# Three-layer network: attention, pooling, convolution, gated recurrence and MLPs

A Trainium2 kernel in raw Bass, and a series of changes to it. Each change is traced through the code, then its result is given.

The kernel runs a residual network of three mixing blocks and three MLPs over 256 tokens plus 16 meta tokens, split across hand-written instruction streams for each engine. Weight slabs pass through a ring of `R = 4` buffers: ScalarE writes the high part `whi`, VectorE (DVE) the remainder `wlo`, and the PE multiplies both against split activations, counting `slab_used`. Results land in eight PSUM banks shared by projections, attention scores, transposes and statistics, and DVE or ScalarE copies them out, DVE counting `gemm_evac` as it takes each column. In the first block, one slot loop interleaves the forgetting attention, the stick-breaking attention (`sb_scores`, `sb_sums`, `sb_values`), pooling and the remaining projection columns. All order between engines comes from explicit semaphore counts, and banks are reused as soon as the awaited count says their reader has finished.

## The inputs

The reference program's inputs, by name, type and shape:

~~~text
x: float32 [1, 256, 1024]
meta_tokens: float32 [16, 1024]
norm1: float32 [1, 1024]
w_in: float32 [1, 1024, 2566]
forget_bias: float32 [1, 6]
pool_w: float32 [1, 4, 64, 64]
pool_scale: float32 [1, 256]
fox_out_gain: float32 [1, 384]
sb_out_gain: float32 [1, 384]
w_out: float32 [1, 1024, 1024]
norm2: float32 [1, 1024]
w_gate: float32 [1, 1024, 2816]
w_up: float32 [1, 1024, 2816]
w_down: float32 [1, 2816, 1024]
final_norm: float32 [1024]
mix_norm_2: float32 [2, 1024]
mlp_norm_2: float32 [2, 1024]
w_up_2: float32 [2, 1024, 4096]
w_down_2: float32 [2, 4096, 1024]
ab_w_in_2: float32 [1, 1024, 2560]
ab_conv_w_2: float32 [1, 31, 512]
ab_ln_g_2: float32 [1, 512]
ab_ln_b_2: float32 [1, 512]
ab_w_out_2: float32 [1, 1024, 1024]
c_w_in_2: float32 [1, 1024, 2048]
c_conv_w_2: float32 [1, 4, 1024]
c_conv_b_2: float32 [1, 1024]
c_w_r_2: float32 [1, 8, 128, 128]
c_b_r_2: float32 [1, 8, 128]
c_w_i_2: float32 [1, 8, 128, 128]
c_b_i_2: float32 [1, 8, 128]
c_lambda_2: float32 [1, 1024]
c_w_out_2: float32 [1, 1024, 1024]
final_norm_2: float32 [1024]
~~~

## The kernel

This version passes the check below. Parts that the changes do not touch are left out, as marked.

~~~python
from contextlib import ExitStack
import concourse.bass as bass
from concourse import mybir
F32 = mybir.dt.float32
F32R = mybir.dt.float32r
ALU = mybir.AluOpType
ACT = mybir.ActivationFunctionType
AX = mybir.AxisListType.X
P = 128
DM = 1024
KC = DM // P
SEQ = 256
NMETA = 16
T1 = NMETA + SEQ
EPS = 1e-6
BIG = 1.0e30
FOX_HEADS = SB_HEADS = 6
HD = 64
QSCALE = HD ** -0.5
POOL_W = 256
FOX_W = FOX_HEADS * HD
MOBA_HEADS = 8
CONV_T = 31
CONV_C = 4
SHIFTS = 4
CONV_Q = 8
CONV_X = SEQ + SHIFTS * (CONV_Q - 1)
LRU_T = 4
LRU_C = 8.0
FF1 = 2816 // P
FF2 = 4096 // P
R = 4
LOOKAHEAD = R - 1
FINAL_D = 5
FINAL_PAIRS = 3
WARM_UP = 16
PIECES = KC // 2
# ... lines 38 to 45 left out
NSLABS = MLP3 + 2 * FF2
EARLY = tuple(n + i for n in (IN1, MLP1, IN2, MLP2, IN3, MLP3) for i in range(2)) + (IN2 - 1, IN3 - 1)
QF, KF, VF, PU, QS, KS, VS = 0, 3, 6, 9, 11, 14, 17
def in1_scale(d):
    return QSCALE if QF <= d < KF or QS <= d < KS else 1.0
def in1_lo(d):
    return NMETA if QF < d < KF or QS <= d < KS else 0
IN1_ORDER = (QF, KF, VF, QF + 1, KF + 1, VF + 1, QF + 2, KF + 2, VF + 2, PU, PU + 1, QS, KS, KS + 1, VS, QS + 1, KS + 2,
             VS + 1, VS + 2, QS + 2)
FOX_READY = 7
ROW1_SLOT = 14
SB_SCORES, SB_SUMS, SB_VALUES = {8: 0, 11: 1, 14: 2}, {10: 0, 13: 1, 16: 2}, {13: 0, 15: 1, 18: 2}
SB_LN, SB_SP, SB_HI, SB_W = SB_SCORES, {9: 0, 12: 1, 15: 2}, {9: 0, 12: 1, 15: 2}, {11: 0, 14: 1, 17: 2}
FOX_COPY, FOX_STAT, FOX_NORM = {7: 0, 11: 1, 15: 2}, {8: 0, 12: 1, 16: 2}, {10: 0, 13: 1, 17: 2}
SB_COPY, SB_STAT, SB_NORM = {14: 0, 16: 1, 18: 2}, {15: 0, 17: 1, 19: 2}, {17: 0, 19: 1, 20: 2}
IN2_FIRST = (0, 4, 2, 6, 1, 5, 3, 7, 8, 12, 16)
GLU_ORDER = (0, 2, 1, 3)
IN2_STEP = {1: 9, 2: 13, 3: 17, 4: 10, 6: 14, 7: 18, 8: 11, 10: 15, 11: 19}
OUT2 = IN2 + 20
PAIR_CHUNK = (0, 1, 2, 7)
CONV_CHUNK = 3
CAT2_STEP = {12: 0, 13: 1, 15: 2, 16: 3, 17: 4}
OUT2_STEP = {13: 0, 14: 1, 16: 2, 17: 3, 18: 4}
OUT2_ORDER = (4, 5, 6, 0, 1, 2, 3, 7)
LN_MEAN_STEP, LN_VAR_STEP = 9, 10
# ... lines 71 to 79 left out
(F_MIX1, F_CAT2, F_CONV, F_LRU) = range(4)
(N_NORM1, N_NORM2, N_MIX0, N_MLP0, N_MIXC, N_MLPC, N_FINAL) = range(7)
RS0 = (0, 1, 2, 4, 5, 6, 7)
PAR = (("norm1", KC), ("norm2", KC), ("final_norm", KC), ("mix_norm_2", 2 * KC), ("mlp_norm_2", 2 * KC),
       ("final_norm_2", KC), ("c_conv_b_2", KC), ("c_b_r_2", KC), ("c_b_i_2", KC), ("c_lambda_2", KC),
       ("pool_scale", 2), ("fox_out_gain", 3), ("sb_out_gain", 3), ("ab_ln_g_2", CONV_C), ("ab_ln_b_2", CONV_C),
       ("c_conv_w_2", LRU_T * KC))
COL = {name: sum(n for _, n in PAR[:i]) for i, (name, _) in enumerate(PAR)}
PAR_N = sum(n for _, n in PAR)
G_PROD = PAR_N
GAIN = {N_NORM1: COL["norm1"], N_NORM2: COL["norm2"], N_MIX0: G_PROD, N_MLP0: COL["mlp_norm_2"],
        N_MIXC: COL["mix_norm_2"] + KC, N_MLPC: COL["mlp_norm_2"] + KC, N_FINAL: COL["final_norm_2"]}
SBQ = (0, 112, 240)
SBC = (0, 256, 400)
SBN = (256, 144, 16)
SBW = 416
FOX_S, MOBA_S = FOX_HEADS, MOBA_HEADS
FOX_U, MOBA_U = 2 * FOX_S, 2 * MOBA_S
FL_P = HD + FOX_HEADS
FOX_N = (NMETA + P, NMETA + SEQ)
FOX_TILES = ((P, NMETA), (P, P, NMETA))
MOBA_N = (P, 2 * P)
MOBA_TILES = ((P,), (P, P))
def build(nc, slabs, xT, par_in, fbias_in, poolw_in, gatew_in, convw_in, out):
    with ExitStack() as ctx:
        def sb(name, shape, dt=F32):
            return ctx.enter_context(nc.sbuf_tensor(name, shape, dt))
        def sem(name):
            return ctx.enter_context(nc.semaphore(name))
        bank = [ctx.enter_context(nc.psum_tensor(f"bank{i}", [P, 512], F32)) for i in range(8)]
# ... lines 110 to 113 left out
        def half(b, j):
            return b[:, SEQ * (j % 2):SEQ * (j % 2) + SEQ]
        def slot_bank(u):
            return acc_bank[3] if u % 2 else gemm_bank[0]
        def col_bank(i):
            return aux_bank if i == 2 else gemm_bank[i % 2]
        def in1_bank(i):
            return acc_bank[0] if i == 3 else col_bank(i)
# ... lines 122 to 210 left out
        sb_stat, sb_std = sem("sb_stat"), sem("sb_std")
        r_masked, w_ready, sbo_ready, sbo_copied = sem("r_masked"), sem("w_ready"), sem("sbo_ready"), sem("sbo_copied")
        pool_d, pool_mixed = sem("pool_d"), sem("pool_mixed")
        hsq, hstat, hstd = sem("hsq"), sem("hstat"), sem("hstd")
        glu, z_pad, convw_loaded = sem("glu"), sem("z_pad"), sem("convw_loaded")
        z_shifted = [sem(f"z_shifted{i}") for i in range(CONV_C)]
        conv_summed, conv = sem("conv_summed"), sem("conv")
        ln_mean, ln_dev, ln_sq, ln_var = sem("ln_mean"), sem("ln_dev"), sem("ln_sq"), sem("ln_var")
        ln_std, ln_norm = sem("ln_std"), sem("ln_norm")
        gatew_loaded = sem("gatew_loaded")
        lam_ln, lam_ready, tap0 = sem("lam_ln"), sem("lam_ready"), sem("tap0")
        lru_sum, lru_gate, lru_exp, lru_aa, lru_m2 = sem("lru_sum"), sem("lru_gate"), sem("lru_exp"), sem("lru_aa"), sem("lru_m2")
        lru_root, lru_gelu, lru_ix, pad0 = sem("lru_root"), sem("lru_gelu"), sem("lru_ix"), sem("pad0")
        dve_chain, act_chain, pool_chain = sem("dve_chain"), sem("act_chain"), sem("pool_chain")
        scaled, fin_ready, stored = sem("scaled"), sem("fin_ready"), sem("stored")
        gatew = vtok[:, :, :].rearrange("p a b -> p (a b)")[:, 0:2 * DM].rearrange("p (g c t) -> p g c t", g=2, c=KC)
        flat = proj[:, :, :].rearrange("p c t -> p (c t)")
        sb_bank = (aux_bank, gemm_bank[1])
        sbo_bank = (half(gemm_bank[0], 0), half(gemm_bank[0], 1), half(aux_bank, 0))
        sbs_bank = (half(gemm_bank[0], 0), half(gemm_bank[0], 1), half(aux_bank, 1))
        consts_done = 13
        def hid_buf(f, last):
            return 2 if f == last else f % 2
        def row_operand(s, k):
            if s == A_LRU and k < 2:
                return hidhi[:, k, :], hidlo[:, k, :]
            return ahi[:, k, NMETA:], alo[:, k, NMETA:]
# ... lines 238 to 258 left out
        def _(pool):
            n = [0]
            def step(ins):
                n[0] += 1
                ins.then_inc(pool_chain, 1)
                pool.wait_ge(pool_chain, n[0])
            def select(buf, op, fill, base, pattern, cm):
                pool.affine_select(out=buf, in_=buf, compare_op=op, fill=fill, base=base,
                                   pattern=pattern, channel_multiplier=cm).then_inc(consts, 1)
            def pair_sums(i, lo=NMETA, n=KC // 2):
                for j in range(n):
                    pool.wait_ge(sq_ready, KC * i + 2 * j + 2)
                    a, b = sq[:, 2 * j, lo:], sq[:, 2 * j + 1, lo:]
                    pool.tensor_tensor(t8[:, j, :] if i == N_MIX0 else a, a, b, ALU.add).then_inc(sum_ready, 1)
            pool.memset(ones[:, :], 1.0).then_inc(consts, 1)
            pool.memset(eps[:, :], EPS).then_inc(consts, 1)
            pool.memset(eps2[:, :], EPS * EPS).then_inc(consts, 1)
# ... lines 276 to 296 left out
            step(pool.memset(zpad[:, :, CONV_T - 1 + SEQ:], 0.0))
            pool.memset(zpad[:, :, 0:CONV_T - 1], 0.0).then_inc(consts, 1)
            pool.wait_ge(gemm_evac, E_IN1 + 2 + IN1_ORDER.index(PU + 1))
            u_ = proj[:, PU:PU + 2, :]
            step(pool.tensor_tensor(win[:, :, 1:], u_[:, :, 1:], u_[:, :, 0:T1 - 1], ALU.add))
            step(pool.tensor_tensor(win2[:, :, 3:], win[:, :, 3:], win[:, :, 1:T1 - 2], ALU.add))
            step(pool.tensor_tensor(win[:, 1, 7:], win2[:, 1, 7:], win2[:, 1, 3:T1 - 4], ALU.add))
            pool.tensor_tensor(win2[:, 1, 15:], win[:, 1, 15:], win[:, 1, 7:T1 - 8], ALU.add).then_inc(pool_d, 1)
            pair_sums(N_NORM2)
            for k in range(CONV_C):
                pool.dma_start(convw[:, k, :, :, :], convw_in[:, k, :, :, :]).then_inc(convw_loaded, 16)
            pair_sums(N_MIX0)
            for i in range(CONV_C):
                k = GLU_ORDER[i]
                pool.wait_ge(glu, i + 1)
                pool.tensor_tensor(zpad[:, k, CONV_T - 1:CONV_T - 1 + SEQ], proj[:, k, NMETA:], sq[:, k, NMETA:], ALU.mult)\
                    .then_inc(z_pad, 1)
                pool.wait_ge(z_pad, i + 1)
                for s in range(SHIFTS):
                    for g in range(4):
                        pool.dma_start(zsh[32 * s:32 * s + 32, k, g, :], zpad[32 * g:32 * g + 32, k, s:s + CONV_X])\
                            .then_inc(z_shifted[i], 16)
            pool.wait_ge(o_ready, FOX_S + MOBA_S)
            for g in range(2):
# ... lines 321 to 326 left out
            for j in range(KC):
                pool.wait_ge(lru_exp, j + 1)
                pool.tensor_tensor(sq[:, j, NMETA:], proj[:, 8 + j, NMETA:], proj[:, 8 + j, NMETA:], ALU.mult).then_inc(lru_aa, 1)
            pair_sums(N_MLPC)
            pair_sums(N_FINAL, n=FINAL_PAIRS)
        @block.scalar
        def _(act):
            chain = [0]
            def link(ins):
                chain[0] += 1
                ins.then_inc(act_chain, 1)
                act.wait_ge(act_chain, chain[0])
            act.dma_start(par[:, 0:PAR_N], par_in).then_inc(par_loaded, 16)
            for c in range(2, KC, 2):
                act.dma_start(h[:, c:c + 2, :], xT[:, c:c + 2, :]).then_inc(x_loaded[c // 2], 16)
            act.dma_start(fbias[:, :], fbias_in).then_inc(small_loaded, 16)
            act.dma_start(poolw[:, :, :], poolw_in).then_inc(small_loaded, 16)
            def split(n, q=0):
                act.wait_ge(raw_loaded[n % R], 16 * (n // R + (1 if n % R >= 2 else 0) + q))
                if n >= R:
                    act.wait_ge(slab_used, n + R * q - R + 1)
                act.activation(whi[:, n % R, :, :], raw[:, n % R, :, :], ACT.Copy).then_inc(hi_done, 1)
            def split_ahead(n, q=0):
                if n not in EARLY and n + LOOKAHEAD < NSLABS:
                    split(n + LOOKAHEAD, q)
            def split_early(n):
                if n - 1 in EARLY:
                    split(n - 1 + LOOKAHEAD)
                split(n + LOOKAHEAD)
                split(n + 1 + LOOKAHEAD)
            def residual_hi(i, lo=NMETA):
                for k in range(KC):
                    act.wait_ge(h_ready, KC * (i - 1) + k + 1)
                    if i < N_FINAL:
                        g = GAIN[i] + k
                        act.activation(ahi[:, k, lo:], h[:, k, lo:], ACT.Copy, scale=par[:, g:g + 1]).then_inc(ahi_ready, 1)
                    else:
                        act.activation(sq[:, k, lo:], h[:, k, lo:], ACT.Square).then_inc(sq_ready, 1)
            def squares(lo=NMETA):
                for k in range(0, KC, 2):
                    act.activation(sq[:, k:k + 2, lo:], h[:, k:k + 2, lo:], ACT.Square).then_inc(sq_ready, 2)
            def exp_ln_tables():
                act.add_instruction(mybir.InstLoadActFuncSet(name=nc.get_next_instruction_name(), act_func_set_id=6))
            def inverse_root(dst, tmp, src, n, least=eps):
                link(act.activation(tmp, src, ACT.Ln, bias=least[:, 0:1], scale=1.0 / n))
                return act.activation(dst, tmp, ACT.Exp, scale=-0.5)
            def norm_factor(i, src, lo=NMETA):
                act.wait_ge(stat_ready, i + 1)
                inverse_root(rstd[:, lo:], std[:, lo:], src, DM).then_inc(rstd_ready, 1)
            def operand_hi(s, f, k):
                act.wait_ge(af_ready, KC * f + k + 1)
                act.activation(row_operand(s, k)[0], af[:, k, :], ACT.Copy).then_inc(ahi_ready, 1)
            def values(i, dst, bank):
                act.wait_ge(vT, i + 1)
                act.activation(vtok[:, 0:2, dst:dst + P], bank[:, 0:2 * P].rearrange("p (a b) -> p a b", a=2), ACT.Copy)
                act.activation(vtok[0:NMETA, 2, dst:dst + P], bank[0:NMETA, 2 * P:3 * P], ACT.Copy).then_inc(v_ready, 1)
# ... lines 383 to 393 left out
            def transposed(s, s0, copies):
                act.wait_ge(pT, s + 1)
                if s >= 1:
                    act.wait_ge(o_ready, s0 + s)
                copies(s % 2).then_inc(pT_copied, 1)
# ... lines 399 to 405 left out
            def moba_copies(t):
                full = P * (t + 1)
                return act.activation(probT[:, :, 0:full], stat_bank[:, :].rearrange("p (a b) -> p a b", a=2)[:, :, 0:full],
                                      ACT.Copy)
# ... lines 410 to 499 left out
            norm_factor(N_NORM2, stat_bank[:, 0:SEQ])
            def swiglu(f, n, q=0, row=True):
                split_ahead(n, 3 * q)
                act.wait_ge(gemm_evac, E_MLP1 + 2 * f + 1 + 8 * q)
# ... lines 504 to 527 left out
            for i in range(len(IN2_FIRST)):
                split_ahead(IN2 + i)
                if i in (1, 3, 5, 7):
                    k = GLU_ORDER[i // 2]
                    act.wait_ge(gemm_evac, E_IN2 + i + 1)
                    act.activation(sq[:, k, NMETA:], proj[:, 4 + k, NMETA:], ACT.Sigmoid).then_inc(glu, 1)
            exp_ln_tables()
            n = IN2 + len(IN2_FIRST)
            for u in range(MOBA_U + 3):
# ... lines 537 to 542 left out
                if u % 2 == 0:
                    if 1 <= u // 2 <= MOBA_S:
                        transposed(u // 2 - 1, FOX_S, moba_copies)
                    if u % 4 == 0 and u < MOBA_U:
                        pair = u // 4
                        act.wait_ge(vT, 7 + pair)
                        act.activation(vtok[:, 0:2, P * pair:P * pair + P],
                                       acc_bank[2][:, 0:2 * P].rearrange("p (g d) -> p g d", g=2), ACT.Copy).then_inc(v_ready, 1)
                    if u // 2 < MOBA_S:
                        probabilities(u // 2, FOX_S, MOBA_N)
                if u >= 6 and u % 4 == 2:
                    pair = u // 4 - 1
                    act.wait_ge(o_ready, FOX_S + 2 * pair + 2)
                    act.activation(af[:, PAIR_CHUNK[pair], :], aux_bank[:, 0:SEQ], ACT.Copy).then_inc(af_ready, 1)
                if 2 <= u <= 2 * CONV_C and u % 2 == 0:
                    i = u // 2 - 1
                    act.wait_ge(conv_summed, i + 1)
                    act.activation(cv[:, GLU_ORDER[i], :], half(acc_bank[3], i), ACT.Copy).then_inc(conv, 1)
                if u == LN_MEAN_STEP:
                    for k in range(CONV_C):
                        act.wait_ge(ln_dev, k + 1)
                        act.activation(sq[:, k, NMETA:], cv[:, k, :], ACT.Square).then_inc(ln_sq, 1)
                if u == LN_VAR_STEP:
                    act.wait_ge(ln_var, 1)
                    inverse_root(r1[:, :], std[:, NMETA:], half(acc_bank[3], 1), CONV_C * P).then_inc(ln_std, 1)
                if u == MOBA_U:
                    for k in range(CONV_C):
# ... lines 570 to 585 left out
            norm_factor(N_MLP0, stat_bank[:, 0:SEQ])
            def squared_relu(f, n, e0, q=0, row=True):
                split_ahead(n, q)
                act.wait_ge(gemm_evac, e0 + f + 1 + 2 * q)
# ... lines 590 to 610 left out
            def gates(k):
                act.wait_ge(lru_sum, k + 1)
                for g, (dst, name) in enumerate(((sq[:, k, NMETA:], "c_b_r_2"), (y[:, k, :], "c_b_i_2"))):
                    b = COL[name] + k
                    act.activation(dst, half(acc_bank[k % 4], g), ACT.Sigmoid, bias=par[:, b:b + 1]).then_inc(lru_gate, 1)
                if k == 0:
                    act.wait_ge(lam_ready, 1)
                act.wait_ge(lru_gate, 2 * k + 1)
                act.activation(t8[:, k, :], sq[:, k, NMETA:], ACT.Tanh, scale=lam[:, 3, k:k + 1])
            def gelus(j0, j1):
                act.wait_ge(gemm_evac, E_IN3 + KC + j1)
                act.activation(proj[:, j0:j1, NMETA:], proj[:, j0:j1, NMETA:], ACT.Gelu_apprx_tanh).then_inc(lru_gelu, j1 - j0)
# ... lines 623 to 663 left out
        def _(dve):
            chain = [0]
            def link(ins):
                chain[0] += 1
                ins.then_inc(dve_chain, 1)
                dve.wait_ge(dve_chain, chain[0])
            def split(n, q=0):
                dve.wait_ge(hi_done, n + 1 + R * q)
                dve.tensor_tensor(wlo[:, n % R, :, :], raw[:, n % R, :, :], whi[:, n % R, :, :].bitcast(F32),
                                  ALU.subtract).then_inc(lo_done, 1)
            def split_ahead(n, q=0):
                if n not in EARLY and n + LOOKAHEAD < NSLABS:
                    split(n + LOOKAHEAD, q)
            def split_early(n):
                if n - 1 in EARLY:
                    split(n - 1 + LOOKAHEAD)
                split(n + LOOKAHEAD)
                split(n + 1 + LOOKAHEAD)
            def operand_lo(s, k):
                dve.wait_ge(ahi_ready, KC * s + k + 1)
                hi, lo = row_operand(s, k)
                dve.tensor_tensor(lo, af[:, k, :], hi.bitcast(F32), ALU.subtract).then_inc(alo_ready, 1)
            def residual_lo(i, s, k, lo=NMETA):
                g = GAIN[i] + k
                dve.wait_ge(ahi_ready, KC * s + k + 1)
                dve.scalar_tensor_tensor(alo[:, k, lo:], h[:, k, lo:], par[:, g:g + 1], ahi[:, k, lo:].bitcast(F32),
                                         ALU.mult, ALU.subtract).then_inc(alo_ready, 1)
# ... lines 691 to 701 left out
            def take(n, src, d, scale=1.0, lo=NMETA, ahead=True):
                dve.wait_ge(slab_used, n + 1)
                dve.scalar_tensor_tensor(proj[:, d, lo:], src[:, lo:T1], scale, rstd[:, lo:],
                                         ALU.mult, ALU.mult).then_inc(gemm_evac, 1)
                if ahead:
                    split_ahead(n)
            def maxima(s, s0, keys, biased):
# ... lines 709 to 714 left out
                for hd in range(2):
                    u = 2 * s + hd
                    dve.wait_ge(s_biased, 2 * s0 + u + 1)
                    dve.tensor_reduce(nmax[:, u:u + 1], ssb[:, hd, 0:n], AX, ALU.max, negate=True).then_inc(m_ready, 1)
            def normalized(s, s0, keys):
                n, u = keys[s % 2], 2 * s
                dve.wait_ge(p_ready, 2 * (s0 + s) + 2)
                link(dve.reciprocal(rinv[:, u:u + 2], rsum[:, u:u + 2]))
                for hd in range(2):
                    pr = prob[:, 2 * (s % 2) + hd, 0:n]
                    dve.tensor_scalar(pr, pr, rinv[:, u + hd:u + hd + 1], None, ALU.mult).then_inc(p_normed, 1)
            def softmax_slot(u, steps, s0, keys, biased):
                if u < 2 * steps:
                    if u % 2 == 0:
                        maxima(u // 2, s0, keys, biased)
                    else:
                        normalized(u // 2, s0, keys)
            dve.wait_ge(par_loaded, 16)
            g0, g1 = COL["final_norm"], COL["mix_norm_2"]
            dve.tensor_tensor(par[:, G_PROD:G_PROD + KC], par[:, g0:g0 + KC], par[:, g1:g1 + KC], ALU.mult).then_inc(gprod, 1)
            link(dve.tensor_tensor(gg[:, :], par[:, g0:g0 + KC], par[:, g0:g0 + KC], ALU.mult))
            for i in range(PIECES):
                for b in range(2):
# ... lines 738 to 742 left out
                    dve.tensor_tensor(wlo[w], raw[w], whi[w].bitcast(F32), ALU.subtract)\
                       .then_inc(lo_done if i == PIECES - 1 else piece_lo, 1)
                for k in (2 * i, 2 * i + 1):
                    residual_lo(N_NORM1, A_NORM1, k, 0)
# ... lines 747 to 749 left out
            dve.wait_ge(small_loaded, 32)
            dve.wait_ge(slab_used, IN1 + 1)
            dve.tensor_tensor(lf[:, 4, :], gemm_bank[0][0:FL_P, 0:T1], rstd[0:FL_P, :], ALU.mult).then_inc(gemm_evac, 1)
            dve.wait_ge(gemm_evac, E_IN1 + 1)
            dve.tensor_scalar(lf[:, 0, :], lf[:, 4, :], fbias[:, 0:1], None, ALU.add).then_inc(fl_x, 1)
            split_ahead(IN1)
            for n in range(IN1 + 1, IN1 + FOX_READY + 1):
                d = IN1_ORDER[n - IN1 - 1]
                take(n, in1_bank(n - IN1), d, in1_scale(d), in1_lo(d))
                if n == IN1 + 5:
                    dve.wait_ge(fl_ln, 1)
                    link(dve.scalar_tensor_tensor(lf[:, 1, :], lf[:, 0, :], 0.0, lf[:, 3, :], ALU.min, ALU.subtract))
                    dve.wait_ge(consts, consts_done)
                    dve.tensor_tensor_scan(cum[:, :], lf[:, 1, :], zero6[:, :], 0.0, ALU.add, ALU.add).then_inc(cum_ready, 1)
                if n in (IN1 + 6, IN1 + 7):
                    for k in range(4 * (n - IN1 - 6), 4 * (n - IN1 - 5)):
                        dve.tensor_scalar(gmat[:, k, :], ones[:, :], gg[:, k:k + 1], None, ALU.mult).then_inc(gprod, 1)
            def fox_bias(s, hd, dst):
                t, n = s % 2, FOX_N[s % 2]
                c = FOX_HEADS * t + 2 * (s // 2) + hd
                return dve.scalar_tensor_tensor(dst, acc_bank[hd][:, 0:n], cumT[:, c:c + 1], fmask[:, t, 0:n],
                                                ALU.add, ALU.add)
            dve.wait_ge(cum_t, 1)
            dve.tensor_scalar(cumT[:, :], aux_bank[:, 0:2 * FOX_HEADS], 1.0, None, ALU.mult).then_inc(cum_t, 1)
            dve.wait_ge(cum_t, 2)
            def head_norm(k):
                g = COL["fox_out_gain"] + k
                dve.scalar_tensor_tensor(af[:, 2 + k, :], y[:, 2 + k, :], par[:, g:g + 1], sq[:, k, NMETA:],
                                         ALU.mult, ALU.mult).then_inc(af_ready, 1)
            for u in range(ROW1_SLOT + KC):
# ... lines 780 to 797 left out
                if u in SB_SP:
                    p = SB_SP[u]
                    dve.wait_ge(z_ln, p + 1)
                    if p >= 1:
                        dve.wait_ge(sb_lo, p)
                    dve.scalar_tensor_tensor(sbs, sbz[p % 2], 0.0, sbt, ALU.max, ALU.add).then_inc(l_ready, 1)
                if u in SB_SUMS:
                    p = SB_SUMS[u]
                    dve.wait_ge(r_ready, p + 1)
                    for hd in range(2):
                        ins = dve.tensor_tensor(sbz[p % 2][:, hd, :], sbz[p % 2][:, hd, :], sb_bank[hd][:, 0:SBW], ALU.subtract)
                    ins.then_inc(r_masked, 1)
                if u == 7:
                    dve.wait_ge(pool_mixed, 1)
                    for c in range(2):
                        g = COL["pool_scale"] + c
                        dve.tensor_scalar(af[:, c, :], half(aux_bank, c), par[:, g:g + 1], None, ALU.mult).then_inc(af_ready, 1)
                if 1 <= u < ROW1_SLOT:
                    d = IN1_ORDER[n - IN1 - 1]
                    take(n, slot_bank(u), d, in1_scale(d), in1_lo(d), ahead=False)
                if u in SB_HI:
                    p = SB_HI[u]
                    dve.wait_ge(sb_hi, p + 1)
                    dve.tensor_tensor(sblo, sbs, sbhi.bitcast(F32), ALU.subtract).then_inc(sb_lo, 1)
                if u >= 1:
                    split_ahead(n)
                if u == 6:
                    dve.wait_ge(pool_d, 1)
                    for w, buf, p0, c in ((2, win, 0, 0), (4, win2, HD, 0), (8, win, 0, 1), (16, win2, HD, 1)):
                        ins = dve.scalar_tensor_tensor(pd[p0:p0 + HD, c, :], buf[p0:p0 + HD, c, NMETA:], 1.0 / w,
                                                       proj[p0:p0 + HD, PU + c, NMETA:], ALU.mult, ALU.subtract)
                    ins.then_inc(pool_d, 1)
                if u in FOX_NORM and u < ROW1_SLOT:
                    dve.wait_ge(hstd, FOX_NORM[u] + 1)
                    head_norm(FOX_NORM[u])
                if u >= ROW1_SLOT and u + 1 < ROW1_SLOT + KC:
                    operand_lo(A_MIX1, u + 1 - ROW1_SLOT)
            acc_add(ACC_OUT1, MLP1 - 1, N_NORM2, A_NORM2)
            split_early(MLP1)
            dve.wait_ge(rstd_ready, RS0[N_NORM2] + 1)
            def swiglu(f, n, q=0, row=True):
                dve.wait_ge(slab_used, n + 1 + 12 * q)
                src = aux_bank if f == 1 else gemm_bank[0]
                dve.tensor_tensor(hidg[:, f % 2, :], src[:, NMETA:T1], rstd[:, NMETA:], ALU.mult).then_inc(gemm_evac, 1)
                split_ahead(n, 3 * q)
                dve.wait_ge(slab_used, n + 2 + 12 * q)
                dve.tensor_tensor(hidu[:, f % 2, :], gemm_bank[1][:, NMETA:T1], rstd[:, NMETA:], ALU.mult).then_inc(gemm_evac, 1)
                dve.wait_ge(gemm_evac, E_MLP1 + 2 * f + 2 + 8 * q)
                dve.wait_ge(act_hid, f + 1 + 4 * q)
# ... lines 847 to 849 left out
                dve.tensor_tensor(hidlo[:, b, :], hid2[:, f % 2, :], hidhi[:, b, :].bitcast(F32),
                                  ALU.subtract).then_inc(hid_lo, 1)
                split_ahead(n + 1, 3 * q)
                if f >= 1 and row:
# ... lines 854 to 867 left out
            link(dve.tensor_scalar(std[:, NMETA:], half(stat_bank, 0), EPS, None, ALU.mult))
            dve.tensor_tensor(std[:, NMETA:], half(stat_bank, 1), std[:, NMETA:], ALU.add).then_inc(var2_ready, 1)
            dve.wait_ge(rstd_ready, RS0[N_MIX0] + 1)
            def final_residual(k):
                if k == 0:
                    dve.wait_ge(rstd_ready, RS0[N_MIX0] + 2)
                g = COL["final_norm"] + k
                dve.scalar_tensor_tensor(h[:, k, NMETA:], h[:, k, NMETA:], par[:, g:g + 1], r1[:, :],
                                         ALU.mult, ALU.mult).then_inc(h_final, 1)
            for i, c in enumerate(IN2_FIRST):
                take(IN2 + i, col_bank(i), c, QSCALE if 8 <= c < 12 else 1.0)
                if i < 4:
                    final_residual(2 * i)
                    final_residual(2 * i + 1)
            def alibi_bias(s, hd, dst):
                t, n = s % 2, MOBA_N[s % 2]
                slope = 2.0 ** (-8.0 * (2 * (s // 2) + hd + 1) / MOBA_HEADS)
                return dve.scalar_tensor_tensor(dst, dist[:, t, 0:n], -slope, gemm_bank[hd][:, 0:n],
                                                ALU.mult, ALU.add)
            n = IN2 + len(IN2_FIRST)
            for u in range(MOBA_U + 3):
# ... lines 889 to 892 left out
                if u == LN_VAR_STEP + 1:
                    dve.wait_ge(ln_std, 1)
                    for k in range(CONV_C):
                        dve.tensor_tensor(cv[:, k, :], cv[:, k, :], r1[:, :], ALU.mult).then_inc(ln_norm, 1)
                if u in IN2_STEP:
                    c = IN2_STEP[u]
                    take(n, acc_bank[n % 2], c, QSCALE if 8 <= c < 12 else 1.0, ahead=n < OUT2 - 1)
                    n += 1
                if u in OUT2_STEP:
                    split_ahead(n)
                    n += 1
                if u in CAT2_STEP and u > max(IN2_STEP) + 1:
                    operand_lo(A_CAT2, CAT2_STEP[u])
                if u == LN_MEAN_STEP:
                    dve.wait_ge(ln_mean, 1)
                    for k in range(CONV_C):
                        dve.scalar_tensor_tensor(cv[:, k, :], half(acc_bank[3], 0), -1.0 / (CONV_C * P), cv[:, k, :],
                                                 ALU.mult, ALU.add).then_inc(ln_dev, 1)
            for i in range(max(CAT2_STEP.values()) + 1, KC):
                operand_lo(A_CAT2, i)
                split_ahead(OUT2 + i)
            acc_add(ACC_OUT2, MLP2 - 1, N_MLP0, A_MLP0)
            split_early(MLP2)
            dve.wait_ge(rstd_ready, RS0[N_MLP0] + 1)
            def squared_relu(f, n, e0, m0, q=0, row=True):
                dve.wait_ge(slab_used, n + 1 + 4 * q)
                dve.scalar_tensor_tensor(hid[:, f % 2, :], col_bank(f)[:, NMETA:T1], 0.0, rstd[:, NMETA:],
# ... lines 920 to 926 left out
                dve.tensor_tensor(hidlo[:, b, :], hid2[:, f % 2, :], hidhi[:, b, :].bitcast(F32),
                                  ALU.subtract).then_inc(hid_lo, 1)
                if f >= 2 and row:
                    split_ahead(n + 1, q)
# ... lines 931 to 946 left out
            link(dve.tensor_tensor(lam[:, 1, :], lam[:, 0, :], lam[:, 2, :], ALU.add))
            dve.tensor_scalar(lam[:, 3, :], lam[:, 1, :], -LRU_C, None, ALU.mult).then_inc(lam_ready, 1)
            acc_add(ACC_MLP2, IN3 - 1, N_MIXC, A_MIXC)
            split_early(IN3)
# ... lines 951 to 981 left out
            def gated_output(j):
                dve.wait_ge(lru_gelu, j + 1)
                dve.tensor_tensor(af[:, j, :], t8[:, j, :], proj[:, j, NMETA:], ALU.mult).then_inc(af_ready, 1)
# ... lines 985 to 1010 left out
        def _(pe):
# ... lines 1012 to 1016 left out
            def slab_ready(n, q=0):
                pe.wait_ge(lo_done, n + 1 + R * q)
            def column(n, bank, q=0, lo=NMETA):
                slab_ready(n, q)
                for k in range(KC):
                    ins = three(bank[:, lo:T1], n, k, ahi[:, k, lo:], alo[:, k, lo:], k == 0, k == KC - 1)
                ins.then_inc(slab_used, 1)
# ... lines 1024 to 1053 left out
            def operand_row(n0, s, i):
                pe.wait_ge(alo_ready, KC * s + i + 1)
                row(n0 + i, *row_operand(s, i), first=(i == 0), last=(i == KC - 1))
            def hidden_row(f, n, m, q=0, first=False):
                pe.wait_ge(hid_lo, m + 1)
                row(n, hidhi[:, f % 2, :], hidlo[:, f % 2, :], q, first)
# ... lines 1060 to 1090 left out
            def values(c, bank):
                for j, m in enumerate(FOX_TILES[1]):
                    ins = pe.transpose(bank[0:m, P * j:P * j + P], proj[:, c, P * j:P * j + m], ident[:, :])
                ins.then_inc(vT, 1)
            def pair_scores(s, s0, qc, kc, k0, keys, banks, extra=None):
                pair, t = s // 2, s % 2
                if s >= 1:
                    pe.wait_ge(s_biased, 2 * (s0 + s))
                n = keys[t]
                for hd in range(2):
                    b = HD * hd
                    ins = pe.matmul(banks[hd][:, 0:n], proj[b:b + HD, qc + pair, NMETA + P * t:NMETA + P * t + P],
                                    proj[b:b + HD, kc + pair, k0:k0 + n], start=True, stop=not extra)
                if extra:
                    for hd in range(2):
                        ins = extra(pair, hd, banks[hd][:, 0:n], n)
                ins.then_inc(s_ready, 1)
# ... lines 1108 to 1127 left out
            for n in range(IN1 + 2, IN1 + FOX_READY + 1):
                if n > IN1 + 3:
                    pe.wait_ge(gemm_evac, E_IN1 + n - IN1 - (3 if n < IN1 + 6 else 1))
                column(n, in1_bank(n - IN1), lo=in1_lo(IN1_ORDER[n - IN1 - 1]))
                if n == IN1 + 2:
# ... lines 1133 to 1136 left out
            values(VF + 1, acc_bank[3])
            pe.wait_ge(cum_ready, 1)
            for t in range(2):
                ins = pe.transpose(aux_bank[:, FOX_HEADS * t:FOX_HEADS * t + FOX_HEADS],
                                   cum[0:FOX_HEADS, NMETA + P * t:NMETA + P * t + P],
                                   ident[0:FOX_HEADS, 0:FOX_HEADS])
            ins.then_inc(cum_t, 1)
            def forgetting(pair, hd, dst, n):
                b = HD * hd
                return pe.matmul(dst, nsel[b:b + FOX_HEADS, 2 * pair + hd, :], cum[b:b + FOX_HEADS, 0:n], start=False, stop=True)
            def fox_transposes(s, hd):
                pe.wait_ge(p_normed, 2 * s + hd + 1)
                if s or hd:
                    pe.wait_ge(fox_T_copied, 2 * s + hd)
                for j, m in enumerate(FOX_TILES[s % 2]):
                    ins = pe.transpose(acc_bank[2][0:m, P * j:P * j + P], prob[:, 2 * (s % 2) + hd, P * j:P * j + m], ident[:, :])
                ins.then_inc(fox_T, 1)
            def fox_values(s):
                pair = s // 2
                pe.wait_ge(fox_T_copied, 2 * s + 2)
                if s % 2 == 0:
                    pe.wait_ge(v_ready, pair + 1)
                    if pair >= 1:
                        pe.wait_ge(o_copied, pair)
                elif pair >= 1:
                    pe.wait_ge(hstd, pair)
                pair_values(s, FOX_TILES, half(stat_bank, pair))
# ... lines 1164 to 1173 left out
                                        proj[b:b + HD, QS + p, NMETA + SBQ[j]:T1], start=(j == 0), stop=(j == 2),
                                        skip_group_check=True)
                ins.then_inc(z_ready, 1)
            def sb_sums(p):
                pe.wait_ge(sb_ones, 2)
                pe.wait_ge(sb_lo, p + 1)
                for hd in range(2):
                    for part in (sbhi, sblo):
                        for a in range(3):
                            for j in range(a, 3):
                                m = P if j < 2 else NMETA
                                c = SBC[a] + SBQ[j] - SBQ[a]
                                ins = pe.matmul(sb_bank[hd][:, c:c + SBN[j]], (tri_r if a == j else ones_r)[0:m, :],
                                                part[0:m, hd, SBC[j]:SBC[j] + SBN[j]],
                                                start=(part is sbhi and j == 0), stop=False, skip_group_check=True)
                ins.then_inc(r_ready, 1)
            def sb_values(p):
                pe.wait_ge(w_ready, p + 1)
                if p == 1:
                    pe.wait_ge(sbo_copied, 1)
                for j in range(3):
                    m = P if j < 2 else NMETA
                    for hd in range(2):
                        b = HD * hd
                        ins = pe.matmul(sbo_bank[p][b:b + HD, SBQ[j]:SEQ], vtok[0:m, j, FOX_W + P * p + b:FOX_W + P * p + b + HD],
                                        sbz[p % 2][0:m, hd, SBC[j]:SBC[j] + SBN[j]], start=(j == 0), stop=(j == 2),
                                        skip_group_check=True)
                ins.then_inc(sbo_ready, 1)
            for u in range(ROW1_SLOT + KC):
                s = u // 2
                if u % 2 == 0 and s < FOX_S:
                    if s == 0:
                        pe.wait_ge(cum_t, 2)
                        pe.wait_ge(v_ready, 2)
                    pair_scores(s, 0, QF, KF, 0, FOX_N, acc_bank[0:2], forgetting)
                if u % 2 == 0 and 2 <= s < FOX_S + 2:
                    fox_values(s - 2)
                if 1 <= s <= FOX_S:
                    fox_transposes(s - 1, u % 2)
                if u == 4:
                    pe.wait_ge(gemm_evac, E_IN1 + 2 + IN1_ORDER.index(VF + 2))
                    values(VF + 2, aux_bank)
                if u == 7:
                    pe.wait_ge(pool_d, 2)
                    pe.wait_ge(small_loaded, 32)
                    pe.wait_ge(v_ready, 3)
                    for g in range(4):
                        b, c = HD * (g % 2), g // 2
# ... lines 1222 to 1229 left out
                if u == 13:
                    pe.wait_ge(v_ready, 4)
                    pe.wait_ge(gemm_evac, E_IN1 + 2 + IN1_ORDER.index(VS + 2))
                    values(VS + 2, acc_bank[0])
                if u in SB_VALUES:
                    if SB_VALUES[u] == 0:
                        pe.wait_ge(v_ready, 4)
                    if SB_VALUES[u] == 1:
                        pe.wait_ge(v_ready, 6)
                    sb_values(SB_VALUES[u])
                if u in FOX_STAT:
                    p = FOX_STAT[u]
                    pe.wait_ge(hsq, p + 1)
                    pe.matmul(half(stat_bank, p), block64[:, :], sq[:, p, NMETA:], start=True, stop=True).then_inc(hstat, 1)
                if u in SB_STAT:
                    p = SB_STAT[u]
                    pe.wait_ge(sb_sq, p + 1)
                    if p >= 1:
                        pe.wait_ge(sb_std, p)
                    pe.matmul(sbs_bank[p], block64[:, :], sq[:, 3 + p, NMETA:], start=True, stop=True).then_inc(sb_stat, 1)
                if u in SB_SCORES:
                    p = SB_SCORES[u]
                    pe.wait_ge(gemm_evac, E_IN1 + 2 + IN1_ORDER.index((KS + 1, KS + 2, QS + 2)[p]))
                    sb_scores(p)
                if u in SB_SUMS:
                    sb_sums(SB_SUMS[u])
                if 1 <= u < ROW1_SLOT:
                    n = IN1 + FOX_READY + u
                    pe.wait_ge(gemm_evac, E_IN1 + n - IN1 - 1)
                    column(n, slot_bank(u), lo=in1_lo(IN1_ORDER[n - IN1 - 1]))
                if u >= ROW1_SLOT:
                    if u == ROW1_SLOT:
                        pe.wait_ge(v_ready, 6)
                        pe.wait_ge(gemm_evac, E_IN1 + 21)
                    operand_row(OUT1, A_MIX1, u - ROW1_SLOT)
# ... lines 1265 to 1293 left out
            def moba_bank(pair):
                pe.wait_ge(v_ready, 7 + pair)
                if pair >= 1:
                    pe.wait_ge(af_ready, KC * F_CAT2 + pair)
            def conv_half(i, part):
                k = GLU_ORDER[i]
                if part == 0:
                    pe.wait_ge(convw_loaded, 16 * CONV_C)
                    pe.wait_ge(z_shifted[i], 16 * 4 * SHIFTS)
                    if i >= 1:
                        pe.wait_ge(conv, i)
                for q in range(part * CONV_Q // 2, (part + 1) * CONV_Q // 2):
                    for g in range(4):
                        ins = pe.matmul(half(acc_bank[3], i)[32 * g:32 * g + 32, :], convw[:, k, g, q, :],
                                        zsh[:, k, g, SHIFTS * q:SHIFTS * q + SEQ], start=(q == 0), stop=(q == CONV_Q - 1),
                                        skip_group_check=True)
                if part == 1:
                    ins.then_inc(conv_summed, 1)
            for u in range(MOBA_U + 3):
                new_pair = u % 4 == 0 and u < MOBA_U
                if new_pair:
                    pe.wait_ge(gemm_evac, taken - (1 if u else 0))
                s = u // 2
                if u % 2 == 0:
# ... lines 1318 to 1335 left out
                    n, taken = n + 1, taken + 1
                if u in OUT2_STEP:
                    if OUT2_STEP[u] == 0:
                        pe.wait_ge(v_ready, 10)
                    operand_row(OUT2, A_CAT2, OUT2_STEP[u])
                    n += 1
                if 1 <= u <= 2 * CONV_C:
                    conv_half((u - 1) // 2, (u - 1) % 2)
                if u == LN_MEAN_STEP:
                    pe.wait_ge(conv, CONV_C)
                    for k in range(CONV_C):
                        ins = pe.matmul(half(acc_bank[3], 0), ones[:, :], cv[:, k, :], start=(k == 0), stop=(k == CONV_C - 1))
                    ins.then_inc(ln_mean, 1)
                if u == LN_VAR_STEP:
                    pe.wait_ge(ln_sq, CONV_C)
                    for k in range(CONV_C):
                        ins = pe.matmul(half(acc_bank[3], 1), ones[:, :], sq[:, k, NMETA:], start=(k == 0),
# ... lines 1353 to 1362 left out
                def column_and_row(f, n, q=0):
                    pe.wait_ge(gemm_evac, q * 2 + (e0 + f - 1))
                    column(n, gemm_bank[f % 2], q)
                    hidden_row(f - 1, n + 1, q * 2 + (m0 + f - 1), q)
# ... lines 1367 to 1397 left out
def lay_out(a, np):
    def column(w, c0, width=P):
        s = np.zeros((P, KC, P), np.float32)
        s[:, :, 0:width] = w[:, c0:c0 + width].reshape(KC, P, width).transpose(1, 0, 2)
        return s.reshape(P, DM)
    def columns(w, order):
        return [column(w, P * c) for c in order]
    def rows(w, order=None):
        return [w[P * k:P * k + P] for k in (order or range(w.shape[0] // P))]
    def behind(ups, downs):
        s = list(ups[0])
        for u, d in zip(ups[1:], downs):
            s += [*u, d]
        return s[:-4] + s[-3:-1] + downs[-3:]
# ... lines 1412 to 1448 left out
def kernel(**inputs):
# ... lines 1450 to 1454 left out
    args = [nc.dram_tensor(k, v.shape, mybir.dt.from_np(v.dtype), kind="ExternalInput").ap() for k, v in arrays.items()]
    out = nc.dram_tensor("out", (P, KC, SEQ), F32, kind="ExternalOutput").ap()
# ... lines 1457 to 1460 left out
~~~

## The check

Each version is built for the chip and then run in the instruction-level simulator with its race detector on. The run must end, and the outputs must be finite and agree with the reference within bounds. A version can fail by a data race (a PSUM bank conflict among them), a semaphore race, a deadlock, NaN or inf, wrong values, a read of memory that it has not written, or a refusal by the build. The simulator fills memory that was never written with NaN and refuses most reads of bytes that still belong to an earlier tile.

## Change 1, to the kernel above

~~~diff
--- before.py
+++ after.py
@@ -226,6 +226,8 @@
         gatew = vtok[:, :, :].rearrange("p a b -> p (a b)")[:, 0:2 * DM].rearrange("p (g c t) -> p g c t", g=2, c=KC)
         flat = proj[:, :, :].rearrange("p c t -> p (c t)")
         sb_bank = (aux_bank, gemm_bank[1])
+        sum_bank = (aux_bank[:, :].rearrange("p (a b) -> p a b", a=2),
+                    gemm_bank[1][:, 0:2 * (SBW - SEQ)].rearrange("p (a b) -> p a b", a=2))
         sbo_bank = (half(gemm_bank[0], 0), half(gemm_bank[0], 1), half(aux_bank, 0))
         sbs_bank = (half(gemm_bank[0], 0), half(gemm_bank[0], 1), half(aux_bank, 1))
         consts_done = 13
@@ -804,9 +806,16 @@
                 if u in SB_SUMS:
                     p = SB_SUMS[u]
                     dve.wait_ge(r_ready, p + 1)
-                    for hd in range(2):
-                        ins = dve.tensor_tensor(sbz[p % 2][:, hd, :], sbz[p % 2][:, hd, :], sb_bank[hd][:, 0:SBW], ALU.subtract)
+                    for a, c0, c1 in ((0, 0, SEQ), (1, SEQ, SBW)):
+                        w = sbz[p % 2][:, :, c0:c1]
+                        ins = dve.tensor_tensor(w, w, sum_bank[a], ALU.subtract)
                     ins.then_inc(r_masked, 1)
+                if u == 6:
+                    dve.wait_ge(pool_d, 1)
+                    for w, buf, p0, c in ((2, win, 0, 0), (4, win2, HD, 0), (8, win, 0, 1), (16, win2, HD, 1)):
+                        ins = dve.scalar_tensor_tensor(pd[p0:p0 + HD, c, :], buf[p0:p0 + HD, c, NMETA:], 1.0 / w,
+                                                       proj[p0:p0 + HD, PU + c, NMETA:], ALU.mult, ALU.subtract)
+                    ins.then_inc(pool_d, 1)
                 if u == 7:
                     dve.wait_ge(pool_mixed, 1)
                     for c in range(2):
@@ -821,12 +830,9 @@
                     dve.tensor_tensor(sblo, sbs, sbhi.bitcast(F32), ALU.subtract).then_inc(sb_lo, 1)
                 if u >= 1:
                     split_ahead(n)
-                if u == 6:
-                    dve.wait_ge(pool_d, 1)
-                    for w, buf, p0, c in ((2, win, 0, 0), (4, win2, HD, 0), (8, win, 0, 1), (16, win2, HD, 1)):
-                        ins = dve.scalar_tensor_tensor(pd[p0:p0 + HD, c, :], buf[p0:p0 + HD, c, NMETA:], 1.0 / w,
-                                                       proj[p0:p0 + HD, PU + c, NMETA:], ALU.mult, ALU.subtract)
-                    ins.then_inc(pool_d, 1)
+                if u in (3, 5):
+                    for k in range(2 * (u - 3), 2 * (u - 3) + 4):
+                        dve.tensor_scalar(gmat[:, k, :], ones[:, :], gg[:, k:k + 1], None, ALU.mult).then_inc(gprod, 1)
                 if u in FOX_NORM and u < ROW1_SLOT:
                     dve.wait_ge(hstd, FOX_NORM[u] + 1)
                     head_norm(FOX_NORM[u])
@@ -1177,15 +1183,20 @@
             def sb_sums(p):
                 pe.wait_ge(sb_ones, 2)
                 pe.wait_ge(sb_lo, p + 1)
-                for hd in range(2):
-                    for part in (sbhi, sblo):
-                        for a in range(3):
-                            for j in range(a, 3):
-                                m = P if j < 2 else NMETA
-                                c = SBC[a] + SBQ[j] - SBQ[a]
-                                ins = pe.matmul(sb_bank[hd][:, c:c + SBN[j]], (tri_r if a == j else ones_r)[0:m, :],
-                                                part[0:m, hd, SBC[j]:SBC[j] + SBN[j]],
-                                                start=(part is sbhi and j == 0), stop=False, skip_group_check=True)
+                first, second = sum_bank
+                def block(j, t, rows=P):
+                    return t[0:rows, :, SBC[j]:SBC[j] + SBN[j]]
+                for part in (sbhi, sblo):
+                    pe.matmul(first, tri_r[:, :], block(0, part), start=(part is sbhi), stop=False, skip_group_check=True)
+                    pe.matmul(first[:, :, SBQ[1]:], ones_r[:, :], block(1, part), start=False, stop=False, skip_group_check=True)
+                for part in (sbhi, sblo):
+                    pe.matmul(second[:, :, 0:SBN[1]], tri_r[:, :], block(1, part), start=(part is sbhi), stop=False,
+                              skip_group_check=True)
+                last = block(2, sbs, NMETA)
+                pe.matmul(first[:, :, SBQ[2]:], ones[0:NMETA, :], last, start=False, stop=True, skip_group_check=True)
+                pe.matmul(second[:, :, SBQ[2] - SBQ[1]:SBN[1]], ones[0:NMETA, :], last, start=False, stop=False,
+                          skip_group_check=True)
+                ins = pe.matmul(second[:, :, SBN[1]:], tri[0:NMETA, :], last, start=False, stop=True, skip_group_check=True)
                 ins.then_inc(r_ready, 1)
             def sb_values(p):
                 pe.wait_ge(w_ready, p + 1)
@@ -1203,14 +1214,14 @@
                 s = u // 2
                 if u % 2 == 0 and s < FOX_S:
                     if s == 0:
-                        pe.wait_ge(cum_t, 2)
-                        pe.wait_ge(v_ready, 2)
+                        pe.wait_ge(cum_ready, 1)
                     pair_scores(s, 0, QF, KF, 0, FOX_N, acc_bank[0:2], forgetting)
                 if u % 2 == 0 and 2 <= s < FOX_S + 2:
                     fox_values(s - 2)
                 if 1 <= s <= FOX_S:
                     fox_transposes(s - 1, u % 2)
                 if u == 4:
+                    pe.wait_ge(cum_t, 2)
                     pe.wait_ge(gemm_evac, E_IN1 + 2 + IN1_ORDER.index(VF + 2))
                     values(VF + 2, aux_bank)
                 if u == 7:
@@ -1255,6 +1266,8 @@
                     sb_sums(SB_SUMS[u])
                 if 1 <= u < ROW1_SLOT:
                     n = IN1 + FOX_READY + u
+                    if u == 1:
+                        pe.wait_ge(v_ready, 2)
                     pe.wait_ge(gemm_evac, E_IN1 + n - IN1 - 1)
                     column(n, slot_bank(u), lo=in1_lo(IN1_ORDER[n - IN1 - 1]))
                 if u >= ROW1_SLOT:
~~~

The change regroups `sb_sums` and its DVE subtraction by key block for both heads, reads `sbs` directly for the last block, adds `gmat` writes, and moves the `pd` step and several PE waits. Two things are to be checked: whether every column of `sum_bank` gets exactly its terms under the `start` flags, and whether `aux_bank` and `acc_bank[3]` are overwritten only after their readers finish.

`first` is `aux_bank` seen as two heads of 256 columns; `second` is 320 columns of `gemm_bank[1]` seen as two heads of 160. `first` receives block 0 on 0:256, block 1 on 112:256 and the 16-row block 2 on 240:256. `second` receives block 1 on 0:144, then block 2 on 128:144 and on 144:160. One `start` opens each bank. By the Trainium skill's PSUM page, later matmuls add where the bit is set and overwrite where it is clear, so 144:160 is written once and the other terms add. DVE subtracts these views from `sbz` columns 0:256 and 256:416, the same blocks. `sbs` is rewritten in slots 12 and 15, after DVE passed `r_ready` in slots 10 and 13.

DVE's copy of `aux_bank` into `cumT` raises `cum_t` to 2, awaited in slot 4 before `values(VF + 2, aux_bank)`. ScalarE's copy of `values(VF + 1, acc_bank[3])` raises `v_ready` to 2, awaited in slot 1 before the column into `slot_bank(1)`, which is `acc_bank[3]`. Slot 0's scores go to `acc_bank[0:2]`, so both readers finish first.

Verdict: it passes the check.

Result: the version passed the check.

## Change 2, to the kernel above

~~~diff
--- before.py
+++ after.py
@@ -60,6 +60,7 @@
 SB_COPY, SB_STAT, SB_NORM = {14: 0, 16: 1, 18: 2}, {15: 0, 17: 1, 19: 2}, {17: 0, 19: 1, 20: 2}
 IN2_FIRST = (0, 4, 2, 6, 1, 5, 3, 7, 8, 12, 16)
 GLU_ORDER = (0, 2, 1, 3)
+TAPS_COLUMN, TAPS_SLOT = {6: 2, 7: 2, 8: 2, 9: 2, 10: 2}, (3, 3, 3, 3, 3, 2, 2, 2)
 IN2_STEP = {1: 9, 2: 13, 3: 17, 4: 10, 6: 14, 7: 18, 8: 11, 10: 15, 11: 19}
 OUT2 = IN2 + 20
 PAIR_CHUNK = (0, 1, 2, 7)
@@ -83,7 +84,7 @@
 PAR = (("norm1", KC), ("norm2", KC), ("final_norm", KC), ("mix_norm_2", 2 * KC), ("mlp_norm_2", 2 * KC),
        ("final_norm_2", KC), ("c_conv_b_2", KC), ("c_b_r_2", KC), ("c_b_i_2", KC), ("c_lambda_2", KC),
        ("pool_scale", 2), ("fox_out_gain", 3), ("sb_out_gain", 3), ("ab_ln_g_2", CONV_C), ("ab_ln_b_2", CONV_C),
-       ("c_conv_w_2", LRU_T * KC))
+       ("c_conv_w_2", LRU_T * KC), ("ab_conv_w_2", CONV_T * CONV_C))
 COL = {name: sum(n for _, n in PAR[:i]) for i, (name, _) in enumerate(PAR)}
 PAR_N = sum(n for _, n in PAR)
 G_PROD = PAR_N
@@ -214,7 +215,7 @@
         hsq, hstat, hstd = sem("hsq"), sem("hstat"), sem("hstd")
         glu, z_pad, convw_loaded = sem("glu"), sem("z_pad"), sem("convw_loaded")
         z_shifted = [sem(f"z_shifted{i}") for i in range(CONV_C)]
-        conv_summed, conv = sem("conv_summed"), sem("conv")
+        conv_summed, conv, conv_taps = sem("conv_summed"), sem("conv"), sem("conv_taps")
         ln_mean, ln_dev, ln_sq, ln_var = sem("ln_mean"), sem("ln_dev"), sem("ln_sq"), sem("ln_var")
         ln_std, ln_norm = sem("ln_std"), sem("ln_norm")
         gatew_loaded = sem("gatew_loaded")
@@ -311,6 +312,8 @@
                 pool.wait_ge(glu, i + 1)
                 pool.tensor_tensor(zpad[:, k, CONV_T - 1:CONV_T - 1 + SEQ], proj[:, k, NMETA:], sq[:, k, NMETA:], ALU.mult)\
                     .then_inc(z_pad, 1)
+                if i == 0:
+                    continue
                 pool.wait_ge(z_pad, i + 1)
                 for s in range(SHIFTS):
                     for g in range(4):
@@ -554,9 +557,9 @@
                     pair = u // 4 - 1
                     act.wait_ge(o_ready, FOX_S + 2 * pair + 2)
                     act.activation(af[:, PAIR_CHUNK[pair], :], aux_bank[:, 0:SEQ], ACT.Copy).then_inc(af_ready, 1)
-                if 2 <= u <= 2 * CONV_C and u % 2 == 0:
-                    i = u // 2 - 1
-                    act.wait_ge(conv_summed, i + 1)
+                if 2 <= u <= 2 * CONV_C - 2 and u % 2 == 0:
+                    i = u // 2
+                    act.wait_ge(conv_summed, i)
                     act.activation(cv[:, GLU_ORDER[i], :], half(acc_bank[3], i), ACT.Copy).then_inc(conv, 1)
                 if u == LN_MEAN_STEP:
                     for k in range(CONV_C):
@@ -874,8 +877,25 @@
                 g = COL["final_norm"] + k
                 dve.scalar_tensor_tensor(h[:, k, NMETA:], h[:, k, NMETA:], par[:, g:g + 1], r1[:, :],
                                          ALU.mult, ALU.mult).then_inc(h_final, 1)
+            def taps(t0, n):
+                k = GLU_ORDER[0]
+                if t0 == 0:
+                    dve.wait_ge(z_pad, 1)
+                for t in range(t0, t0 + n):
+                    w = COL["ab_conv_w_2"] + CONV_C * t + k
+                    z = zpad[:, k, t:t + SEQ]
+                    if t == 0:
+                        link(dve.tensor_scalar(cv[:, k, :], z, par[:, w:w + 1], None, ALU.mult))
+                    elif t < CONV_T - 1:
+                        link(dve.scalar_tensor_tensor(cv[:, k, :], z, par[:, w:w + 1], cv[:, k, :], ALU.mult, ALU.add))
+                    else:
+                        dve.scalar_tensor_tensor(cv[:, k, :], z, par[:, w:w + 1], cv[:, k, :], ALU.mult, ALU.add)\
+                           .then_inc(conv_taps, 1)
+                return t0 + n
+            tap = 0
             for i, c in enumerate(IN2_FIRST):
                 take(IN2 + i, col_bank(i), c, QSCALE if 8 <= c < 12 else 1.0)
+                tap = taps(tap, TAPS_COLUMN.get(i, 0))
                 if i < 4:
                     final_residual(2 * i)
                     final_residual(2 * i + 1)
@@ -903,8 +923,11 @@
                     n += 1
                 if u in CAT2_STEP and u > max(IN2_STEP) + 1:
                     operand_lo(A_CAT2, CAT2_STEP[u])
+                if u < len(TAPS_SLOT):
+                    tap = taps(tap, TAPS_SLOT[u])
                 if u == LN_MEAN_STEP:
                     dve.wait_ge(ln_mean, 1)
+                    dve.wait_ge(conv_taps, 1)
                     for k in range(CONV_C):
                         dve.scalar_tensor_tensor(cv[:, k, :], half(acc_bank[3], 0), -1.0 / (CONV_C * P), cv[:, k, :],
                                                  ALU.mult, ALU.add).then_inc(ln_dev, 1)
@@ -1300,8 +1323,8 @@
                 if part == 0:
                     pe.wait_ge(convw_loaded, 16 * CONV_C)
                     pe.wait_ge(z_shifted[i], 16 * 4 * SHIFTS)
-                    if i >= 1:
-                        pe.wait_ge(conv, i)
+                    if i >= 2:
+                        pe.wait_ge(conv, i - 1)
                 for q in range(part * CONV_Q // 2, (part + 1) * CONV_Q // 2):
                     for g in range(4):
                         ins = pe.matmul(half(acc_bank[3], i)[32 * g:32 * g + 32, :], convw[:, k, g, q, :],
@@ -1339,10 +1362,11 @@
                         pe.wait_ge(v_ready, 10)
                     operand_row(OUT2, A_CAT2, OUT2_STEP[u])
                     n += 1
-                if 1 <= u <= 2 * CONV_C:
-                    conv_half((u - 1) // 2, (u - 1) % 2)
+                if 1 <= u <= 2 * CONV_C - 2:
+                    conv_half((u + 1) // 2, (u - 1) % 2)
                 if u == LN_MEAN_STEP:
-                    pe.wait_ge(conv, CONV_C)
+                    pe.wait_ge(conv, CONV_C - 1)
+                    pe.wait_ge(conv_taps, 1)
                     for k in range(CONV_C):
                         ins = pe.matmul(half(acc_bank[3], 0), ones[:, :], cv[:, k, :], start=(k == 0), stop=(k == CONV_C - 1))
                     ins.then_inc(ln_mean, 1)
~~~

The change computes the convolution of chunk `GLU_ORDER[0]` as 31 chained taps on DVE and leaves three chunks to the PE. Two things are to be checked: whether the renumbered waits on `z_shifted`, `conv` and `conv_summed` match their increments and protect each half of `acc_bank[3]`, and whether `taps` reads finished `zpad` and weights and completes `cv` before the mean reads it.

Pool's `continue` skips the shifted copies for i = 0, and `conv_half((u + 1) // 2, (u - 1) % 2)` visits i = 1, 2, 3 in slots 1 to 6. `conv_summed` counts 1, 2, 3, and ScalarE awaits 1, 2, 3. Before i = 2 and i = 3 the PE awaits `conv` at 1 and 2, the copy of the preceding chunk, and the mean awaits `CONV_C - 1` = 3. These numbers agree.

The taps add up too: five columns of 2 and slots totalling 21 make 31. Yet `taps(tap, TAPS_COLUMN.get(i, 0))` is called for every column, and at i = 0 that is `taps(0, 0)`. The test `if t0 == 0:` holds, so DVE stops at `dve.wait_ge(z_pad, 1)` with no tap to do.

Pool raises `z_pad` only after `glu` reaches 1. ScalarE's first `glu` sits at its i = 1, behind `gemm_evac` at E_IN2 + 2. DVE has taken one column, count E_IN2 + 1; the next increment is `take(IN2 + 1)`, behind its own wait. DVE waits for Pool, Pool for ScalarE, ScalarE for DVE.

Verdict: it deadlocks.

Result: the version deadlocked.

~~~text
DeadlockException: Deadlock detected!
simulate(): machine quiescent with 8 timeline(s) still parked — deadlock:
  Core 0: DVE waits for PL, PL waits for ACT, ACT waits for DVE.
  The program has branches, so an instruction said to be still to come may never run.
  Core 0: DVE is stuck at I-2208 (EventSemaphore, just before kernel.py:878): z_pad (Sem179) is 0 and must be >= 1. PL I-213 (TensorTensor, kernel.py:313) would add 1, but PL is stuck at it; 3 more instructions would add to it.
  Core 0: PL is stuck at I-213 (TensorTensor, kernel.py:313): glu (Sem178) is 0 and must be >= 1. ACT I-936 (Activation, kernel.py:536) would add 1, but ACT is stuck at it; 3 more instructions would add to it.
[cut]
~~~

## Change 3, on top of change 1

This one passes the check and is taken as given; later changes start from it.

~~~diff
--- before.py
+++ after.py
@@ -763,9 +763,6 @@
                     link(dve.scalar_tensor_tensor(lf[:, 1, :], lf[:, 0, :], 0.0, lf[:, 3, :], ALU.min, ALU.subtract))
                     dve.wait_ge(consts, consts_done)
                     dve.tensor_tensor_scan(cum[:, :], lf[:, 1, :], zero6[:, :], 0.0, ALU.add, ALU.add).then_inc(cum_ready, 1)
-                if n in (IN1 + 6, IN1 + 7):
-                    for k in range(4 * (n - IN1 - 6), 4 * (n - IN1 - 5)):
-                        dve.tensor_scalar(gmat[:, k, :], ones[:, :], gg[:, k:k + 1], None, ALU.mult).then_inc(gprod, 1)
             def fox_bias(s, hd, dst):
                 t, n = s % 2, FOX_N[s % 2]
                 c = FOX_HEADS * t + 2 * (s // 2) + hd
~~~

## Change 4, on top of change 3

~~~diff
--- before.py
+++ after.py
@@ -1263,8 +1263,6 @@
                     sb_sums(SB_SUMS[u])
                 if 1 <= u < ROW1_SLOT:
                     n = IN1 + FOX_READY + u
-                    if u == 1:
-                        pe.wait_ge(v_ready, 2)
                     pe.wait_ge(gemm_evac, E_IN1 + n - IN1 - 1)
                     column(n, slot_bank(u), lo=in1_lo(IN1_ORDER[n - IN1 - 1]))
                 if u >= ROW1_SLOT:
~~~

The change deletes the PE's wait for `v_ready` to reach 2 before the column of slot 1. Two things are to be checked: whether ScalarE's copy of `values(VF + 1, acc_bank[3])` into `vtok` is ordered before that column overwrites `acc_bank[3]`, and whether `fox_values` still finds each pair's part of `vtok` complete through its own `v_ready` wait.

`values(VF + 1, acc_bank[3])` fills `acc_bank[3]`, and ScalarE's `values` copies it into `vtok` behind `vT` at 2, signalling only `v_ready`. In slot 1 the PE writes `slot_bank(1)`, the same bank, with 272 columns of IN1 + 8. The waits left between are `cum_ready`, `gemm_evac` at E_IN1 + 7 and `lo_done` for slab IN1 + 8. The transposes read `proj` chunk `VF + 1`, stored by the take of IN1 + 6, which is count E_IN1 + 7. On DVE's queue that take follows both `split_ahead(IN1 + 5)`, which splits slab IN1 + 8, and the scan behind `cum_ready`. All three counts therefore belong to work before the transposes, and none covers ScalarE's copy.

`fox_values` awaits `v_ready` at `pair + 1`, so pair 0 awaits 1 and pair 1 awaits 2. That keeps `vtok` reads behind the copies, but it first runs in slot 4, after the overwrite. The PE's write and ScalarE's read of `acc_bank[3]` stand unordered in one bank, a collision by the Trainium skill's PSUM page, and the column can destroy values not yet copied.

Verdict: it fails with a data race.

Result: the version failed with a data race.

~~~text
PsumBankConflict: PSUM bank conflict (core 0): Activation READ(bank5) and the earlier PE WRITE(bank5) both use PSUM bank 5, partitions 0-31, and nothing orders them: the earlier instruction is PE instruction #234 and engine Activation is only synchronized with PE instructions through #218. Two engines may not access one 2048-byte PSUM bank within the same 32-partition quadrant at the same time, reads included and whether or not their bytes overlap (here partitions 0-127 on PE and 0-127 on Activation): the bank is one single-ported RAM per partition and the hardware does not arbitrate. On trn2 the NEFF runs to completion and NRT reports TRAINIUM_NC_ERROR_TYPE_PSUM_COLLISION (NRT_EXEC_COMPLETED_WITH_ERR, code 1004), a colliding read can return corrupted data and a colliding Activation or DVE write is mostly dropped; measured for every pairing of a PE write, an Activation read or write and a DVE read or write in one block, clean across quadrants and across banks. Order the two with a semaphore wait, or put them on different banks. (neuron-cc's scheduler fences such pairs, in a pass concourse does not run; Tile serializes the accesses to each PSUM bank.)
[cut]
~~~
